# A change to a kernel

A Trainium2 kernel in raw Bass. Each change is traced through the code before it is run; then its result is given, and at the end why.

## The inputs

From the reference program:

~~~python
D_MODEL = 1024
BATCH = 1
SEQ = 1024
DEPTH = 2
DEC_BATCH = 8
DEC_SEQ = 8
PAST_LEN = 4096
PAGE_SIZE = 128
HEAD_DIM = 64
A_HEADS = 8
A_KV_HEADS = 2
A_GROUP = A_HEADS // A_KV_HEADS
A_WINDOW = 128
A_Q = A_HEADS * HEAD_DIM
A_KV = A_KV_HEADS * HEAD_DIM
B_WIDTH = D_MODEL // 2
CONV_WIDTH = 3
C_WIDTH = D_MODEL // 2
POOL_WINDOWS = (2, 4, 8, 16)
C_GROUPS = len(POOL_WINDOWS)
C_GROUP_WIDTH = C_WIDTH // C_GROUPS
POOL_MAX = max(POOL_WINDOWS)
D_HEADS = 8
D_QKV = D_HEADS * HEAD_DIM
D_BRANCHES = ((128, 1), (512, 4), (2048, 16))
D_WINDOW_MAX = max(w for w, _ in D_BRANCHES)
EVEN_IN = A_Q + 2 * A_KV + 3 * B_WIDTH
EVEN_MIX = A_Q + B_WIDTH
ODD_IN = C_WIDTH + 3 * D_QKV
ODD_MIX = C_WIDTH + D_QKV
D_MLP = 4 * D_MODEL
N_EVEN = (DEPTH + 1) // 2
N_ODD = DEPTH // 2
DEEPNORM_ALPHA = (2 * DEPTH) ** 0.25
DEEPNORM_BETA = (8 * DEPTH) ** -0.25
LN_EPS = 1e-5
kernel_name = "hybrid_swa_conv_pool_dilated_step"
~~~

The reference program's inputs, by name, type and shape:

~~~text
x_prompt: float32 [1, 1024, 1024]
x_sample: float32 [8, 8, 1024]
cache_a_k: float32 [1, 8, 128, 2, 64]
cache_a_v: float32 [1, 8, 128, 2, 64]
state_b_conv: float32 [1, 8, 2, 512]
state_c_pool: float32 [1, 8, 15, 512]
cache_d_k: float32 [1, 8, 2048, 8, 64]
cache_d_v: float32 [1, 8, 2048, 8, 64]
even_w_in: float32 [1, 1024, 2304]
even_b_in: float32 [1, 2304]
a_sinks: float32 [1, 8]
b_conv_w: float32 [1, 3, 512]
even_w_out: float32 [1, 1024, 1024]
even_b_out: float32 [1, 1024]
odd_w_in: float32 [1, 1024, 2048]
odd_b_in: float32 [1, 2048]
c_w_group: float32 [1, 4, 128, 128]
c_scale: float32 [1, 512]
odd_w_out: float32 [1, 1024, 1024]
odd_b_out: float32 [1, 1024]
mlp_w1: float32 [2, 1024, 4096]
mlp_w2: float32 [2, 4096, 1024]
ln1_g: float32 [2, 1024]
ln1_b: float32 [2, 1024]
ln2_g: float32 [2, 1024]
ln2_b: float32 [2, 1024]
~~~

## The kernel

This version passes the check below. Parts that the changes do not touch are left out, as marked.

~~~python
import numpy as np
import concourse.bass as bass
from concourse import mybir
from contextlib import ExitStack
P = 128
D_MODEL, SEQ, DEC_BATCH, DEC_SEQ = 1024, 1024, 8, 8
NS = DEC_BATCH * DEC_SEQ
NT = SEQ + NS
KC = D_MODEL // P
HD = 64
A_HEADS, A_WINDOW = 8, 128
B_WIDTH, CONV_W = 512, 3
# ... lines 13 to 19 left out
QSCALE = HD ** -0.5
# ... lines 21 to 32 left out
EVEN_IN, EVEN_OUT, MLP_TILES, ODD_IN, ODD_OUT = 18, 8, 12, 16, 8
T_EIN = 0
T_EOUT = T_EIN + EVEN_IN
T_MLP = (T_EOUT + EVEN_OUT, T_EOUT + EVEN_OUT + MLP_TILES + ODD_IN + ODD_OUT)
T_OIN = T_MLP[0] + MLP_TILES
T_OOUT = T_OIN + ODD_IN
# ... lines 39 to 44 left out
C_CSCALE = C_OBIN + ODD_IN
# ... lines 46 to 51 left out
U_OOUT = U_OIN + 3 * ODD_IN + 12
# ... lines 53 to 60 left out
Z_BANKS = ((0, 1, 2, 3), (0, 1, 2, 3), (4, 5, 7, 6), (4, 5, 7, 6), (0, 1, 2, 3), (0, 1, 2, 3), (4, 5, 6, 7))
Z_DONE = (4, 9, 13, 17, 21, 26, 30)
Z_FREE = (5, 9, 13, 17, 22, 26, 30)
BY_SCALAR = (1, 2, 3, 4, 5, 6, 7, 8)
ROW_BASE = [0]
for _r in range(N_SUPERS):
    ROW_BASE.append(ROW_BASE[-1] + (20 if _r in NORM_SUPER else 18))
LN_AT = {3: 6, 4: 7, 6: 8}
# ... lines 69 to 75 stand in the diff
KEYS_D = NB_D * P + NS
COPY_PARTS = 12
PAIRS_D = 4
STEPS_D = 8 * PAIRS_D
PER_SEQ = STEPS_D // DEC_BATCH
QB_ORDER = (7, 0, 6, 1, 5, 2, 4, 3)
N_JOBS_A = 17
def build(nc, io):
# ... lines 84 to 86 left out
    with ctx:
# ... lines 88 to 105 left out
        Y = at("Y", [P, KC, NT], F32, o_hr)
        HR = at("HR", [P, 4, NT], F32, o_hr)
        KT = at("KT", [P, 2, NS], F32, o_hr + 16 * NT)
# ... lines 109 to 132 left out
        KTD = at("KTD", [P, 4, NT], F32, o_xr)
# ... lines 134 to 152 left out
        BNEW = at("BNEW", [P, DEC_BATCH, NS], F32, o_scr + 16384)
# ... lines 154 to 161 left out
        KN = at("KN", [NS, 512], F32, o_kn)
        PK = at("PK", [P, 4, P], F32R, o_kn)
        VN = small("VN", [NS, 512])
        PKZ = at("PKZ", [P, 6, 2, NS], F32R, o_kn)
# ... lines 166 to 195 left out
        PS = ctx.enter_context(nc.psum_tensor("PS", [P, 8, 512], F32))
        def bank(b, n=512):
            return PS[:, b, 0:n]
        def sem(name):
            return ctx.enter_context(nc.semaphore(name))
# ... lines 201 to 218 left out
        kn_mm, kn_evac = sem("kn_mm"), sem("kn_evac")
# ... lines 220 to 223 left out
        sd_mm, sd_min, sd_exp, sd_prob = sem("sd_mm"), sem("sd_min"), sem("sd_exp"), sem("sd_prob")
# ... lines 225 to 249 left out
        def rows_of(t):
            return NS if t == N_TILES - 1 else P
# ... lines 252 to 256 left out
        def row_units(R, q):
            first = SET_UNIT[q] + (2 if R in NORM_SUPER and q == 4 else 0)
            return [(first + 2 * i + n, t, n) for i, t in enumerate(TILE_SETS[q]) for n in range(2)]
# ... lines 260 to 266 left out
        def job_a(n):
            pair, qb = divmod(n, 8)
            if n == N_JOBS_A - 1:
                return 0, 0, 192, 2, 0
            return (pair, qb, P, 1, 0) if qb == 0 else (pair, qb, 2 * P, 2, (qb - 1) * P)
        def step_d(m):
            return m // 8, QB_ORDER[m % 8]
        def units_d(m):
            nk = step_d(m)[1] + 1
            return [(k, min(4, nk - k)) for k in range(0, nk, 4)]
        unit_base = [0]
        for m in range(STEPS_D):
            unit_base.append(unit_base[-1] + len(units_d(m)))
# ... lines 280 to 283 left out
        def parts_d(m):
            n = 2 * (step_d(m)[1] + 1)
# ... lines 286 to 312 left out
        def _(sp):
            def weight(t, first=0):
                if t >= NRAW:
                    sp.wait_ge(w_split, t - NRAW + 1)
                sp.dma_start(WR[:, t % NRAW, :], io["w"][t, :, :]).then_inc(w_in[t % NRAW], 16)
# ... lines 318 to 320 left out
            def mlp_weights(l):
                for t in range(T_MLP[l] + 4, T_MLP[l] + 8):
                    weight(t)
# ... lines 324 to 330 left out
                with sp.Fori(0, N_Z) as i:
# ... lines 332 to 334 left out
                    for n, (j, r) in enumerate(((3, 1), (0, 2), (1, 3), (2, 0))):
# ... lines 336 to 338 left out
            weight(0)
            for p in range(4):
                k, c = slice(2 * p, 2 * p + 2), slice(0, GROUP[0][1])
                sp.dma_start(X[:, k, c], io["x"][:, k, c]).then_inc(x_in[p], 16)
            weight(1)
            weight(2)
            for g in (1, 2):
                c = slice(GROUP[g][0], GROUP[g][0] + GROUP[g][1])
                for h in range(2):
                    k = slice(h * KC // 2, (h + 1) * KC // 2)
                    sp.dma_start(X[:, k, c], io["x"][:, k, c]).then_inc(x_in[2 + 2 * g + h], 16)
                if g == 1:
                    weight(3)
            for t in range(4, 9):
                weight(t)
            sp.wait_ge(vt_evac, 3)
            sp.wait_ge(kn_evac, 1)
# ... lines 356 to 358 left out
            for b in range(DEC_BATCH):
                rows = slice(b * DEC_SEQ, (b + 1) * DEC_SEQ)
                sp.dma_start(io["a_ks"][b, A_WINDOW - DEC_SEQ:, :], KN[rows, 0:P]).then_inc(stored_a, 16)
                sp.dma_start(io["a_vs"][b, A_WINDOW - DEC_SEQ:, :], VNA[rows, :]).then_inc(stored_a, 16)
            for t in range(9, T_EOUT + 4):
                weight(t)
            sp.wait_ge(oa_evac, N_JOBS_A)
            sp.wait_ge(stored_a, 16 * 18)
            def rows_in(q):
                tiles = TILE_SETS[q]
                if len(tiles) == 1:
                    sp.dma_start(XT[0:NS, tiles[0], :], io["xt"][SEQ:NT, :]).then_inc(x0_in[q], 16)
# ... lines 371 to 374 left out
            sp.dma_start(TG[:, 0, :], io["rows"][0, :, :]).then_inc(tables_in, 16)
            rows_in(0)
            rows_in(1)
            for t in range(T_EOUT + 4, T_EOUT + 6):
                weight(t)
# ... lines 380 to 386 left out
            weight(T_EOUT + 6)
            weight(T_EOUT + 7)
            sp.wait_ge(res_ready, 9)
            for e in range(2):
                sp.dma_start(TG[:, e, :], io["rows"][1 + e, :, :]).then_inc(tables_in, 16)
            for t in range(T_MLP[0], T_MLP[0] + 4):
                weight(t)
            mlp_weights(0)
            for t in range(T_OIN - 4, T_OIN - 2):
                weight(t)
            sp.wait_ge(res_ready, 18)
            for e in range(2):
                sp.dma_start(TG[:, e, :], io["rows"][3 + e, :, :]).then_inc(tables_in, 16)
            for t in range(T_OIN - 2, T_OIN + 2):
# ... lines 401 to 417 stand in the diff
            sp.wait_ge(p_evac, U_OIN + 36)
            for c in range(4):
                sp.dma_start(io["d_k"][:, c, :], KTD[:, c, 0:SEQ]).then_inc(stored_d, 16)
            sp.wait_ge(p_mm, U_OOUT - 3)
            def load_bias(c):
                sp.dma_start(TH[:, c % 2, :, :], io["th"][c, :, :, :]).then_inc(th_in[c % 2], 16)
            def load_keys(b, e):
# ... lines 425 to 444 left out
            sp.wait_ge(kn_evac, 2)
# ... lines 446 to 448 left out
            for b in range(DEC_BATCH):
                sp.dma_start(io["d_ks"][b, D_WINDOW - DEC_SEQ:, :], KN[b * DEC_SEQ:(b + 1) * DEC_SEQ, :]).then_inc(stored_s, 16)
            for b in range(DEC_BATCH):
# ... lines 452 to 458 left out
                if b in (2, 4):
                    c = b // 2 + 1
                    sp.wait_ge(sd_min, 2 * unit_base[8 * (c - 1)])
# ... lines 462 to 464 left out
            for t in range(T_OOUT + 2, T_OOUT + 4):
                weight(t)
            sp.wait_ge(ss_mm, 3 * DEC_BATCH)
            for q, tiles in enumerate(TILE_SETS):
                t = slice(tiles[0], tiles[-1] + 1)
                sp.dma_start(XT[:, t, :], io["spill"][:, t, :]).then_inc(xr_in[q], 16)
            sp.wait_ge(pt_mm, turn["values", DEC_BATCH - 1] + 1)
            for e in range(2):
                sp.dma_start(TG[:, e, :], io["rows"][6 + e, :, :]).then_inc(tables_in, 16)
            for t in range(T_OOUT + 4, T_OOUT + 8):
                weight(t)
            for b in range(DEC_BATCH):
                rows = slice(b * DEC_SEQ, (b + 1) * DEC_SEQ)
                sp.dma_start(io["d_vs"][b, D_WINDOW - DEC_SEQ:, :], VN[rows, :]).then_inc(stored_s, 16)
# ... lines 479 to 481 left out
            for t in range(T_MLP[1], T_MLP[1] + 4):
                weight(t)
            mlp_weights(1)
            for t in range(W_TILES - 4, W_TILES):
                weight(t)
            sp.wait_ge(res_ready, 36)
            for e in range(2):
                sp.dma_start(TG[:, e, :], io["rows"][8 + e, :, :]).then_inc(tables_in, 16)
            for n, t in enumerate(NORM_ORDER):
# ... lines 491 to 498 left out
        def _(pool):
# ... lines 500 to 525 left out
            def mlp(l):
# ... lines 527 to 532 left out
                with pool.Fori(0, N_Z) as i:
# ... lines 534 to 536 left out
                    for n, (j, r) in enumerate(((2, 1), (3, 2), (0, 3), (1, 0), (2, 4), (3, 1), (0, 2), (1, 3), (2, 0))):
# ... lines 538 to 545 left out
            between(1, T_OIN)
            for t in range(T_OIN + 4, T_MLP[1]):
# ... lines 548 to 550 left out
        def _(act):
# ... lines 552 to 555 left out
            def split_high(stage, src, groups=(0, 1, 2), halves=(0, 1)):
                for g in groups:
# ... lines 558 to 560 left out
                    for h in halves:
                        if stage == 0:
                            act.wait_ge(x_in[2 + 2 * g + h], 16)
                        k = slice(h * KC // 2, (h + 1) * KC // 2)
                        act.activation(XS[:, 0, k, c0:c0 + gw], src[:, k, c0:c0 + gw], ACT.Copy).then_inc(x_hi, 1)
            for p in range(4):
                k, c = slice(2 * p, 2 * p + 2), slice(0, GROUP[0][1])
                act.wait_ge(x_in[p], 16)
                act.activation(XS[:, 0, k, c], X[:, k, c], ACT.Copy).then_inc(x_hi, 1)
# ... lines 570 to 577 left out
            def ln_back(l, g, chunks):
                c0, gw = GROUP[g]
                for k in chunks:
# ... lines 581 to 583 left out
                    act.activation(turned_back(l, g, k), bank(back_bank(k), gw), ACT.Identity,
                                   scale=col(C_LNG + KC * l + k), bias=col(C_LNB + KC * l + k)).then_inc(b_evac, 1)
                for k in chunks:
                    if not high_by_vector(l, g):
                        act.wait_ge(b_evac, 24 * l + 8 * g + k + 1)
                        act.activation(XS[:, 0, k, c0:c0 + gw], turned_back(l, g, k), ACT.Copy).then_inc(b_hi, 1)
# ... lines 590 to 621 left out
            def v_evac(n, g, dst, last):
                act.wait_ge(vt_mm, n + 1)
                b = PS[:, 4 + n % 2, 0:384].rearrange("p (t f) -> p t f", t=3)
                if g < 2:
                    act.activation(dst, b, ACT.Copy).then_inc(vt_evac, 1)
                else:
                    act.activation(dst, b[:, 0:2, :], ACT.Copy)
                    act.activation(last, b[0:NS, 2, :], ACT.Copy).then_inc(vt_evac, 1)
            for g in range(3):
                nt = 3 if g < 2 else 2
                v_evac(g, g, VA[:, 3 * g:3 * g + nt, :], VNA[0:NS, :])
            act.wait_ge(kn_mm, 1)
            act.activation(KN[:, 0:P], PS[0:NS, 4, 0:P], ACT.Copy).then_inc(kn_evac, 1)
# ... lines 635 to 638 left out
            def a_exp(n):
                pair, qb, w, nk, k0 = job_a(n)
# ... lines 641 to 646 left out
            def a_turned(n):
                pair, qb, w, nk, k0 = job_a(n)
# ... lines 649 to 651 left out
                src = PS[:, 2:4, :].rearrange("p a (b f) -> p (a b) f", f=P)
                if n < N_JOBS_A - 1:
                    act.activation(PTA[:, 0:4 * nk, :], src[:, 0:4 * nk, :], ACT.Copy).then_inc(pta_evac, 1)
                else:
                    act.activation(PTA[:, 0:4, :], src[:, 0:4, :], ACT.Copy)
                    act.activation(PTA[0:NS, 4:8, :], src[0:NS, 4:8, :], ACT.Copy).then_inc(pta_evac, 1)
            def a_out(n):
                pair, qb, w, nk, k0 = job_a(n)
                act.wait_ge(oa_mm, n + 1)
                if n < N_JOBS_A - 1:
                    act.activation(Y[:, 2 * pair:2 * pair + 2, qb * P:qb * P + P],
                                   PS[:, 4, 0:256].rearrange("p (c f) -> p c f", c=2), ACT.Copy).then_inc(oa_evac, 1)
                else:
                    act.activation(Y[:, 0:4, SEQ:NT].rearrange("p c (b i) -> p b c i", b=DEC_BATCH),
                                   PS[:, 4, 0:256].rearrange("p (b c i) -> p b c i", b=DEC_BATCH, c=4), ACT.Copy)\
# ... lines 667 to 675 left out
            for h in range(2):
                split_high(1, Y, (0, 1, 2), (h,))
            def hidden_super(l, i, weave, copy):
                for g, (c0, gw) in enumerate(GROUP):
                    for j in range(4):
# ... lines 681 to 685 left out
                        act.activation(RT[:, u % 2, 0:gw], bank(4 + u % 2, gw), ACT.Relu).then_inc(h_evac, 1)
# ... lines 687 to 691 left out
                        act.activation(HID[:, 0, j, c0:c0 + gw], ST[:, u % 2, 0:gw], ACT.Copy).then_inc(hid_hi, 1)
# ... lines 693 to 705 left out
            def hidden_raw(l, i, copy):
                base = 12 * i + 12 * N_Z * l
                def high(op, k, c, sq, add, done):
# ... lines 709 to 713 left out
                    act.activation(AR[:, op % 2, 0, :, :], HR[:, k:k + 2, c:c + 512], ACT.Copy).then_inc(a_hi, 1)
                for g, (c0, gw) in enumerate(GROUP):
                    for j in range(4):
# ... lines 717 to 719 left out
                        act.activation(RT[:, u % 2, 0:gw], bank(4 + u % 2, gw), ACT.Relu).then_inc(zh_evac, 1)
# ... lines 721 to 732 left out
            def mlp(l, name, out):
                ln_super(2 * l)
                hidden_super(l, 0, 2 * l, (name, out, N_HB - 1))
                with act.Fori(0, N_Z) as i:
                    hidden_raw(l, i, (name, out, i))
                hidden_super(l, 1, None, (name, out, N_HB - 2))
            mlp(0, "cache_d_k", "d_ks")
# ... lines 740 to 751 stand in the diff
                    act.wait_ge(sd_min, 2 * unit_base[m + 1] - 1 + h)
                    act.activation(probs_d(m)[:, h, 0:w], probs_d(m)[:, h, 0:w], ACT.Exp, scale=-1.0,
                                   bias=MND[:, m % 4, h:h + 1], accum_out=SMU[:, m % 4, h:h + 1]).then_inc(sd_exp, 1)
            def d_turned(m, e):
                i, n = parts_d(m)[e]
                k = turn["d", m, e]
                act.wait_ge(pt_mm, k + 1)
                if m >= 2:
                    act.wait_ge(od_mm, m - 1)
                act.activation(turned_d(m)[:, i:i + n, :],
                               PS[:, turn_bank(k), 0:n * P].rearrange("p (b f) -> p b f", f=P), ACT.Copy).then_inc(pt_evac, 1)
            def q_block_diag(b):
                s = b % 2
                act.activation(QBD[0:HD, s, :, 0:DEC_SEQ], Y[0:HD, 4:8, SEQ + 8 * b:SEQ + 8 * b + 8], ACT.Copy)
                act.activation(QBD[HD:P, s, :, DEC_SEQ:2 * DEC_SEQ], Y[HD:P, 4:8, SEQ + 8 * b:SEQ + 8 * b + 8],
                               ACT.Copy).then_inc(qbd_ready, 1)
# ... lines 768 to 771 left out
            def s_turned(b, e):
# ... lines 773 to 775 left out
                pb = PS[:, turn_bank(k), :].rearrange("p (b f) -> p b f", f=P)
                ins = act.activation(PTS[:, 4 * e:4 * e + nb, :], pb[:, 0:nb, :], ACT.Copy)
                if e == 2:
                    ins = act.activation(PTS[0:NS, NB_D, :], pb[0:NS, 2, :], ACT.Copy)
                ins.then_inc(pt_evac, 1)
            def s_scaled(b):
# ... lines 782 to 784 left out
                act.activation(OS[:, :], PS[:, turn_bank(k), 0:P], ACT.Copy, scale=RDS[:, 0:1]).then_inc(pt_evac, 1)
            def s_output(b):
                k = turn["output", b]
                act.wait_ge(pt_mm, k + 1)
                o = PS[:, turn_bank(k), 0:P].rearrange("p (c r) -> p c r", c=4)
                act.activation(Y[0:HD, 4:8, SEQ + 8 * b:SEQ + 8 * b + 8], o[0:HD, :, 0:DEC_SEQ], ACT.Copy)
                act.activation(Y[HD:P, 4:8, SEQ + 8 * b:SEQ + 8 * b + 8], o[HD:P, :, DEC_SEQ:2 * DEC_SEQ], ACT.Copy)\
# ... lines 792 to 803 left out
            def mix_high(piece):
                k = slice(2 * piece, 2 * piece + 2)
                act.activation(XS[:, 0, k, 0:GROUP[0][1]], Y[:, k, 0:GROUP[0][1]], ACT.Copy).then_inc(y_hi, 1)
# ... lines 807 to 832 left out
            split_high(2, Y, (1,), (0,))
            new_tokens_step(STEPS_D)
            split_high(2, Y, (2,), (0,))
            act.wait_ge(od_evac, STEPS_D)
            act.wait_ge(pt_evac, len(turn))
            split_high(2, Y, (0, 1, 2), (1,))
            mlp(1, "cache_d_v", "d_vs")
            def last_stats(p):
                n, t = 27 + p, NORM_ORDER[p]
                r, e = rows_of(t), slice(n % 2, n % 2 + 1)
# ... lines 843 to 852 left out
                act.activation(VV[0:r, e], SQ[0:r, e], ACT.Copy, scale=1.0 / D_MODEL).then_inc(mean_ready, 1)
                act.wait_ge(mean_ready, i + 1)
                act.activation(SD[0:r, e], VV[0:r, e], ACT.Sqrt, bias=EPSC[0:r, :]).then_inc(std_ready, 1)
            def last_root(p):
                n, r = 27 + p, rows_of(NORM_ORDER[p])
                e = slice(n % 2, n % 2 + 1)
# ... lines 859 to 863 left out
        def _(dve):
# ... lines 865 to 869 left out
            def split_low(stage, src, groups=(0, 1, 2), halves=(0, 1)):
                for g in groups:
                    c0, gw = GROUP[g]
                    for h in halves:
                        k = slice(h * KC // 2, (h + 1) * KC // 2)
# ... lines 875 to 897 left out
            def ln_stats(l, p):
                n, t = 9 * l + p, NORM_ORDER[p]
                r, e = rows_of(t), slice(n % 2, n % 2 + 1)
# ... lines 901 to 916 left out
            def last_norm(p):
                n, t = 27 + p, NORM_ORDER[p]
                r, e = rows_of(t), slice(n % 2, n % 2 + 1)
# ... lines 920 to 945 left out
            def ln_residual(l, t):
                r = rows_of(t)
                dve.wait_ge(bt_mm, 24 * l + 8 * (t // 3) + 8)
                dve.wait_ge(tables_in, 16 * (3, 6, 8)[l])
                link(dve.scalar_tensor_tensor(out=XT[0:r, t, :], in0=XT[0:r, t, :], scalar=ALPHA, in1=TG[0:r, 0, :],
                                              op0=ALU.mult, op1=ALU.mult))
                if l == 1:
                    dve.wait_ge(tables_used, 1)
                    dve.tensor_tensor(XT[0:r, t, :], XT[0:r, t, :], TG[0:r, 1, :], ALU.add).then_inc(res_ready, 1)
                else:
                    dve.scalar_tensor_tensor(out=XT[0:r, t, :], in0=TG[0:r, 1, :], scalar=ALPHA, in1=XT[0:r, t, :],
                                             op0=ALU.mult, op1=ALU.add).then_inc(res_ready, 1)
            def taken(u):
                return bank(6 + u % 2)
# ... lines 960 to 965 left out
            for p in range(4):
                k, c = slice(2 * p, 2 * p + 2), slice(0, GROUP[0][1])
# ... lines 968 to 974 left out
            def ein_evac(t, g, u):
# ... lines 976 to 978 left out
                pw = gw - (NS if g == 2 else 0)
# ... lines 980 to 987 left out
                elif t < 6:
                    dve.tensor_scalar(Y[:, t - 2, c0:c0 + gw], ps, bias, -QSCALE, ALU.add, ALU.mult).then_inc(p_evac, 1)
# ... lines 990 to 1017 left out
            def a_bias(n):
                pair, qb, w, nk, k0 = job_a(n)
# ... lines 1020 to 1043 left out
            def a_norm(n):
                pair, qb, w, nk, k0 = job_a(n)
# ... lines 1046 to 1092 left out
            def sums(base, R, q, only=None):
                for v, t, n in row_units(R, q):
# ... lines 1095 to 1097 left out
                    dve.tensor_tensor(XT[:, t, 512 * n:512 * n + 512], XT[:, t, 512 * n:512 * n + 512],
                                      bank(row_bank(q, t, n, R)), ALU.add).then_inc(r_evac, 1)
# ... lines 1100 to 1104 left out
            def norm_super(R, t0):
# ... lines 1106 to 1120 left out
                for n in range(2):
                    dve.wait_ge(r_mm, base + 15 + n)
                    dve.tensor_copy(XT[:, N_TILES - 1, 512 * n:512 * n + 512], bank(4 + n)).then_inc(r_evac, 1)
# ... lines 1124 to 1127 left out
            def out_first(l):
                R = 4 * l
                for q, tiles in enumerate(TILE_SETS):
# ... lines 1131 to 1144 left out
                    if l == 0 and q == 0:
                        split_low(1, Y, (2,), (0,))
# ... lines 1147 to 1149 left out
                        dve.memset(XT[NS:P, N_TILES - 1, :], 0.0)
                    if l and q == 0:
                        split_low(2, Y, (2,), (0,))
# ... lines 1153 to 1155 left out
                    if q in (1, 2, 3):
                        split_low(1 + l, Y, (q - 1,), (1,))
# ... lines 1158 to 1160 left out
            def hidden_low(l, i, weave):
                for g, (c0, gw) in enumerate(GROUP):
# ... lines 1163 to 1180 left out
            def down_first(l):
                R = 2 + 4 * l
                for q, tiles in enumerate(TILE_SETS):
                    for t in tiles:
                        ln_residual(2 * l, t)
# ... lines 1186 to 1192 left out
            def to_basis(l):
                dve.wait_ge(r_evac, ROW_BASE[3 + 4 * l])
                c12, c21, c22 = XT[:, 0:4, 512:1024], XT[:, 4:8, 0:512], XT[:, 4:8, 512:1024]
                for n, (out, other) in enumerate(((c22, c12), (c21, c22), (c12, c21))):
# ... lines 1197 to 1204 left out
            def strassen(l, i):
# ... lines 1206 to 1217 left out
                def taken_in(first, accs, banks, op):
                    for e, (acc, b) in enumerate(zip(accs, banks)):
                        dve.wait_ge(z_mm, mm + (first + e))
                        dve.tensor_tensor(acc, acc, bank(b), op).then_inc(z_evac, 1)
# ... lines 1222 to 1290 left out
            def mlp(l):
# ... lines 1292 to 1304 left out
                if l == 0:
                    norm_super(3, T_OIN)
# ... lines 1307 to 1309 left out
            def oin_evac(s, g, j, u):
# ... lines 1311 to 1314 left out
                if s == 0:
                    dve.tensor_scalar(Y[:, 4 + j, c0:c0 + gw], ps, bias, -QSCALE, ALU.add, ALU.mult).then_inc(p_evac, 1)
                elif s == 1:
                    if g == 2:
                        dve.tensor_scalar(US[:, j, :, POOL_HIST:],
                                          ps[:, gw - NS:gw].rearrange("p (b i) -> p b i", b=DEC_BATCH), bias, None, ALU.add)
                        gw -= NS
                    dve.tensor_scalar(Y[:, j, c0:c0 + gw], ps[:, 0:gw], bias, None, ALU.add).then_inc(p_evac, 1)
                elif s == 2:
                    if g == 0 and j == 0:
                        dve.wait_ge(spilled, 32)
                    dve.tensor_scalar(KTD[:, j, c0:c0 + gw], ps, bias, None, ALU.add).then_inc(p_evac, 1)
                else:
                    dve.tensor_scalar(VT1[:, (4 * g + j) % 2, 0:gw], ps, bias, None, ALU.add).then_inc(p_evac, 1)
            def pooled_sums(c, part):
                u, src, dst, step = Y[:, c, 0:SEQ], PA, PB, 2
                if part == 0:
                    dve.tensor_copy(UO[:, c, :], Y[:, c, SEQ - POOL_HIST:SEQ]).then_inc(uo_ready, 1)
# ... lines 1333 to 1338 left out
            def pooled(c):
                w = POOL_WINDOWS[c]
                u, src = Y[:, c, 0:SEQ], PB if c % 2 else PA
# ... lines 1342 to 1356 left out
                                         in0=src[:, :, POOL_HIST:], scalar=1.0 / w, in1=us[:, :, POOL_HIST:],
                                         op0=ALU.mult, op1=ALU.subtract).then_inc(po_ready, 1)
            def group_evac(c, u0):
                for g, (c0, gw) in enumerate(GROUP):
                    dve.wait_ge(p_mm, u0 + g + 1)
                    dve.tensor_scalar(Y[:, c, c0:c0 + gw], taken(u0 + g)[:, 0:gw], col(C_CSCALE + c), None, ALU.mult)\
                       .then_inc(p_evac, 1)
# ... lines 1364 to 1381 stand in the diff
                            pooled_sums(0, 0)
                            pooled(0)
            group_evac(0, U_OIN + 36)
            for g in range(3):
                for j in range(4):
                    oin_evac(3, g, j, U_OIN + 39 + 7 * g + j)
                    if j < 2:
# ... lines 1389 to 1395 left out
            def d_scores(m):
                c, qb = step_d(m)
                w = P * (qb + 1)
                if m % 8 == 0:
                    dve.wait_ge(th_in[c % 2], 16 * (c // 2 + 1))
                if m >= 4:
                    dve.wait_ge(pt_mm, turn["d", m - 4, len(parts_d(m - 4)) - 1] + 1)
                us = units_d(m)
                for e, (k, nk) in enumerate(us):
                    u = unit_base[m] + e
                    dve.wait_ge(sd_mm, u + 1)
                    for h in range(2):
                        if e:
                            dve.wait_ge(sd_min, 2 * u - 1 + h)
                        low = MND[:, m % 4, h:h + 1] if e + 1 == len(us) else MNA[:, m // 2 % 2, h:h + 1]
                        dve.tensor_tensor_reduce(out=probs_d(m)[:, h, k * P:(k + nk) * P],
                                                 in0=bank(2 * (u % 2) + h, nk * P),
                                                 in1=TH[:, c % 2, h, SEQ - w + k * P:SEQ - w + (k + nk) * P],
                                                 scale=1.0, scalar=MNA[:, m // 2 % 2, h:h + 1] if e else -NEG,
                                                 op0=ALU.add, op1=ALU.min, accum_out=low).then_inc(sd_min, 1)
            def d_norm(m):
                w = P * (step_d(m)[1] + 1)
# ... lines 1418 to 1422 left out
            def d_output(m):
                c, qb = step_d(m)
                dve.wait_ge(od_mm, m + 1)
                dve.tensor_copy(Y[:, 4 + c, qb * P:qb * P + P], bank(7, P)).then_inc(od_evac, 1)
            def s_scores(b, e):
# ... lines 1428 to 1436 left out
                dve.tensor_tensor_reduce(out=SMS[:, k0:k1], in0=bank(6, k1 - k0), in1=BS[:, k0:k1], scale=1.0,
# ... lines 1438 to 1443 left out
            def mix_low(piece):
                k = slice(2 * piece, 2 * piece + 2)
                dve.wait_ge(y_hi, piece + 1)
                ins = dve.tensor_tensor(XS[:, 1, k, 0:GROUP[0][1]], Y[:, k, 0:GROUP[0][1]],
                                        XS[:, 0, k, 0:GROUP[0][1]].bitcast(F32), ALU.subtract)
                ins.then_inc(x_split if piece else y_split, 1)
            d_scores(0)
            d_scores(1)
            d_norm(0)
            d_scores(2)
            dve.wait_ge(bs_in, 32)
            for m in range(STEPS_D):
# ... lines 1456 to 1462 left out
                if m + 3 < STEPS_D:
                    d_scores(m + 3)
# ... lines 1465 to 1474 left out
            split_low(2, Y, (1,), (0,))
# ... lines 1476 to 1487 left out
            for n in range(2):
                dve.wait_ge(r_mm, base + 15 + n)
                dve.tensor_copy(XT[:, N_TILES - 1, 512 * n:512 * n + 512], bank(4 + n)).then_inc(r_evac, 1)
# ... lines 1491 to 1498 left out
        def _(pe):
            def product(out, slot, off, nk, src, cols, done, parts=(), middle=None):
                c0, gw = cols
                n = 0
                for k in range(nk):
# ... lines 1504 to 1506 left out
                    if middle is not None and k == nk // 2:
                        middle()
                    for a, b in ((0, 0), (1, 0), (0, 1)):
                        last = pe.matmul(out[:, 0:gw], WS[:, slot, a, (off + k) * P:(off + k + 1) * P],
                                         src[:, b, k, c0:c0 + gw], start=(n == 0), stop=(n == 3 * nk - 1))
                        n += 1
                last.then_inc(done, 1)
            def unit(u, t, g, middle=None, parts=()):
# ... lines 1515 to 1518 left out
                product(bank(6 + u % 2), t % NSLOT, 0, KC, XS, GROUP[g], p_mm, parts, middle)
            def ln_back(l, g, chunks):
                for k in chunks:
# ... lines 1522 to 1526 left out
                    for tt in range(3):
                        last = pe.transpose(PS[:, back_bank(k), tt * P:tt * P + P],
# ... lines 1529 to 1533 left out
            def row_super(base, R, t0, w_base, src, chunk, ready, pack, hidden=None):
                norm = NORM_SUPER.index(R) if R in NORM_SUPER else None
                shift = 2 if norm is not None else 0
                for q, tiles in enumerate(TILE_SETS):
# ... lines 1538 to 1541 left out
                    for k, units in [(k, [u]) for u in row_units(R, q) for k in range(4)] if tail else \
# ... lines 1543 to 1548 left out
                        for v, t, n in units:
# ... lines 1550 to 1573 left out
                            x = slice(t * P, t * P + P)
# ... lines 1575 to 1578 left out
                            for i, (rows, f) in enumerate(pairs):
                                last = pe.matmul(bank(b), rows, WS[:, (t0 + k) % NSLOT, f, 512 * n:512 * n + 512],
# ... lines 1581 to 1585 left out
                    if norm is not None and q == 3:
                        pe.wait_ge(r_evac, base + 10)
                        for n in range(2):
                            pe.matmul(bank(4 + n), SEL[:, :], XT[:, N_TILES - 1, 512 * n:512 * n + 512],
                                      start=True, stop=True).then_inc(r_mm, 1)
            def v_transpose(n, src, gw):
                if n >= 2:
                    pe.wait_ge(vt_evac, n - 1)
                for tt in range(3):
                    r = min(P, gw - tt * P)
                    last = pe.transpose(PS[0:r, 4 + n % 2, tt * P:tt * P + P], src[:, tt * P:tt * P + r], IDN[:, :])
                last.then_inc(vt_mm, 1)
            def first_product(slot, terms, done=None):
                for n, a, b, k in terms:
                    last = pe.matmul(bank(6 + slot % 2, GROUP[0][1]), WS[:, slot, a, k * P:k * P + P],
# ... lines 1601 to 1646 left out
            pe.transpose(PS[0:NS, 4, 0:P], KTA[:, SEQ:NT], IDN[:, :]).then_inc(kn_mm, 1)
            def a_scores(n):
                pair, qb, w, nk, k0 = job_a(n)
# ... lines 1650 to 1652 left out
                s = PS[:, 0:2, :].rearrange("p a (b f) -> p (a b) f", f=256)
                if n < N_JOBS_A - 1:
                    for e in range(2):
                        for half in range(2):
                            rows = slice(half * HD, half * HD + HD)
                            last = pe.matmul(s[:, 2 * half + e, 0:w], Y[rows, 2 * pair + e, qb * P:qb * P + P],
                                             KTA[rows, k0:k0 + w], start=True, stop=True)
                else:
                    pe.wait_ge(kct_in, 16)
                    pe.wait_ge(qs_ready, 1)
                    for b in range(DEC_BATCH):
                        for half in range(2):
                            rows = slice(half * HD, half * HD + HD)
                            o = s[32 * (b % 4):32 * (b % 4) + 32, 2 * half + b // 4, :]
                            q = QS[rows, b, :, :].rearrange("p c i -> p (c i)")
                            pe.matmul(o[:, 0:P], q, KCT[rows, b, :], start=True, stop=True)
                            last = pe.matmul(o[:, P:192], q, KTA[rows, SEQ:NT], start=True, stop=True)
                last.then_inc(sa_mm, 1)
            def a_turn(n):
                pair, qb, w, nk, k0 = job_a(n)
# ... lines 1673 to 1675 left out
                o = PS[:, 2:4, :].rearrange("p a (b f) -> p (a b) f", f=P)
                for half in range(2):
                    for e in range(2):
                        i = 2 * half + e
                        if n < N_JOBS_A - 1:
                            for kb in range(nk):
                                last = pe.transpose(o[:, 2 * (half * nk + kb) + e, :], SMA[:, i, kb * P:kb * P + P], IDN[:, :])
                        else:
                            pe.transpose(o[:, i, :], SMA[:, i, 0:P], IDN[:, :])
                            last = pe.transpose(o[0:NS, 4 + i, :], SMA[:, i, P:192], IDN[:, :])
                last.then_inc(pta_mm, 1)
            def a_values(n):
                pair, qb, w, nk, k0 = job_a(n)
# ... lines 1689 to 1691 left out
                else:
                    pe.wait_ge(kn_evac, 1)
                if n < N_JOBS_A - 1:
                    for kb in range(nk):
                        for half in range(2):
                            i = 2 * (half * nk + kb)
                            hd = slice(half * HD, half * HD + HD)
                            last = pe.matmul(PS[hd, 4, 0:256], VA[:, k0 // P + kb, hd],
                                             PTA[:, i:i + 2, :].rearrange("p c f -> p (c f)"),
                                             start=(kb == 0), stop=(kb == nk - 1))
                else:
                    pe.wait_ge(vca_in, 16)
                    for half in range(2):
                        hd = slice(half * HD, half * HD + HD)
                        pe.matmul(PS[hd, 4, 0:256], VNA[0:NS, hd],
                                  PTA[0:NS, 4 + 2 * half:6 + 2 * half, :].rearrange("p c f -> p (c f)"),
                                  start=True, stop=False)
                    for b in range(DEC_BATCH):
                        for half in range(2):
                            hd = slice(half * HD, half * HD + HD)
                            r = 32 * (b % 4)
                            last = pe.matmul(PS[hd, 4, 32 * b:32 * b + 32], VCA[:, b, hd],
# ... lines 1714 to 1743 left out
            def hidden_super(l, i, weave):
                t0 = T_MLP[l]
                for g in range(3):
# ... lines 1747 to 1750 left out
                    for j in range(4):
# ... lines 1752 to 1759 left out
                        product(bank(4 + u % 2), (t0 + j) % NSLOT, 0, KC, XS, GROUP[g], h_mm, (),
# ... lines 1761 to 1767 left out
            def hidden_raw(l, i):
                for g in range(3):
                    for j in range(4):
# ... lines 1771 to 1776 left out
                        product(bank(4 + u % 2), z_slot(j), 0, KC, XS, GROUP[g], zh_mm)
            def strassen(l, i):
                evac = 30 * i + (Z_SUMS * l + 3)
                def tail(b, rows, op, first):
                    for k in range(2):
                        for f in range(2):
                            last = pe.matmul(bank(b), PKZ[:, rows + k, :, :].rearrange("p e f -> p (e f)"),
# ... lines 1784 to 1787 left out
                def quarter(op, first, taken):
                    for e in range(4):
                        if taken[e]:
                            pe.wait_ge(z_evac, evac + taken[e])
                        for k in range(2):
                            for n, (a, f) in enumerate(((0, 0), (0, 1), (1, 0))):
                                last = pe.matmul(bank(Z_BANKS[op][e]), AR[:, op % 2, a, k, e * P:e * P + P],
# ... lines 1795 to 1832 left out
                down_super(l, 1, 3 + 4 * l)
            out_projection(0, T_EOUT, XS_MIX0)
            mlp(0)
            def group_product(c, u0):
                if c == 0:
                    pe.wait_ge(gw_in, 16)
                pe.wait_ge(po_ready, c + 1)
                for g, (c0, gw) in enumerate(GROUP):
# ... lines 1841 to 1846 stand in the diff
                    if s == 0:
                        pe.wait_ge(x_split, XS_LN1 + 8 * (g + 1))
                    for j in range(4):
                        n = 4 * g + j
                        woven = s == 0
                        if woven and n == 1:
                            pe.wait_ge(r_evac, ROW_BASE[4] - 2)
                        v = 2 * n
                        unit(U_OIN + (12 * s + 4 * g if s < 3 else 39 + 7 * g) + j, T_OIN + 4 * s + j, g,
                             (lambda: ln_weave(1, v)) if woven else None)
                        if woven:
                            ln_weave(1, v + 1)
                        if s == 3 and n:
                            pg, pj = divmod(n - 1, 4)
                            pe.wait_ge(p_evac, U_OIN + 39 + 7 * pg + pj + 1)
# ... lines 1862 to 1867 stand in the diff
                if s == 2:
                    pe.wait_ge(p_evac, U_OIN + 36)
                    pe.wait_ge(b_evac, 48)
                    for c in range(4):
# ... lines 1872 to 1888 stand in the diff
                k = turn["d", m, e]
                pe.wait_ge(sd_prob, 2 * m + 1 + (i + n - 1) // nk)
                if k >= 2:
                    pe.wait_ge(pt_evac, k - 1)
                for j in range(n):
                    h, kb = divmod(i + j, nk)
                    last = pe.transpose(PS[:, turn_bank(k), j * P:j * P + P], probs_d(m)[:, h, kb * P:kb * P + P], IDN[:, :])
                last.then_inc(pt_mm, 1)
            def d_values(m):
                c, qb = step_d(m)
                nk = qb + 1
# ... lines 1900 to 1902 left out
                for kb in range(nk):
                    for h in range(2):
                        last = pe.matmul(PS[h * HD:h * HD + HD, 7, 0:P], VD[:, kb, (2 * c + h) * HD:(2 * c + h) * HD + HD],
                                         turned_d(m)[:, h * nk + kb, :], start=(kb == 0), stop=(kb == nk - 1))
                last.then_inc(od_mm, 1)
            def s_scores(b, e):
# ... lines 1909 to 1914 left out
                for c in range(4):
                    last = pe.matmul(PS[32 * c:32 * c + 32, 6, 0:kw], QBD[:, b % 2, c, :], KCS[e][:, c, :], start=True, stop=True)
                if e == 2:
                    for c in range(4):
                        last = pe.matmul(PS[32 * c:32 * c + 32, 6, kw:kw + NS], QBD[:, b % 2, c, :], KTD[:, c, SEQ:NT],
                                         start=True, stop=True)
                last.then_inc(ss_mm, 1)
            def s_turn(b, e):
# ... lines 1923 to 1925 left out
                for i in range(PIECES_S[e]):
                    last = pe.transpose(PS[:, turn_bank(k), i * P:i * P + P], SMS[:, (4 * e + i) * P:(4 * e + i + 1) * P], IDN[:, :])
                if e == 2:
                    last = pe.transpose(PS[0:NS, turn_bank(k), 2 * P:3 * P], SMS[:, NB_D * P:], IDN[:, :])
                last.then_inc(pt_mm, 1)
            def s_values(b):
# ... lines 1932 to 1935 left out
                for i in range(NB_D):
                    for c in range(4):
                        pe.matmul(PS[32 * c:32 * c + 32, turn_bank(k), 0:P], PTS[:, i, 32 * c:32 * c + 32],
                                  VCD[:, i, c * P:c * P + P], start=(i == 0), stop=False)
                for c in range(4):
                    last = pe.matmul(PS[32 * c:32 * c + 32, turn_bank(k), 0:P], PTS[0:NS, NB_D, 32 * c:32 * c + 32],
                                     VN[:, c * P:c * P + P], start=False, stop=True)
                last.then_inc(pt_mm, 1)
            def s_output(b):
# ... lines 1945 to 1947 left out
                pe.transpose(PS[:, turn_bank(k), 0:P], OS[:, :], IDN[:, :]).then_inc(pt_mm, 1)
            def new_tokens_step(m, turns=(0, 1, 2)):
                for what, b in new_tokens(m):
                    if what == "turn":
                        for e in turns:
                            s_turn(b, e)
                    elif what == "values":
                        s_values(b)
                    else:
                        s_output(b)
# ... lines 1958 to 1964 stand in the diff
                n = len(parts_d(m))
                for e in range(min(2, n)):
                    d_turn(m, e)
                if m:
                    d_values(m - 1)
                for e in range(2, n):
                    d_turn(m, e)
# ... lines 1972 to 1976 left out
                if m + 3 < STEPS_D:
                    d_scores(m + 3)
# ... lines 1979 to 1993 left out
def tables():
# ... lines 1995 to 1998 left out
    t["sel"][p, p % NS] = 1.0
# ... lines 2000 to 2005 left out
    for half in range(2):
        s = sl[4 * half + c][:, None]
        for quad in range(2):
            dist = A_WINDOW + i[:, None] - p[None, :]
            old = np.where((dist >= 0) & (dist <= A_WINDOW), s * dist, -NEG)
            nb, ni = np.arange(NS)[None, :] // 8, np.arange(NS)[None, :] % 8
# ... lines 2012 to 2020 left out
    rows = np.zeros((NB_D, P), int)
    for blk in range(8):
        rows[blk] = 16 * p + blk
    for e in range(2):
        rows[8 + e] = 16 * (96 + p % 32) + 8 + 2 * (p // 32) + e
    dist = D_WINDOW + i[:, None] - rows.reshape(-1)[None, :]
    t["bs"] = np.where(live, s * dist - dilated(dist), 0)
    nb, ni = np.arange(NS)[None, :] // 8, np.arange(NS)[None, :] % 8
# ... lines 2029 to 2033 left out
def kernel(x_prompt, x_sample, cache_a_k, cache_a_v, state_b_conv, state_c_pool, cache_d_k, cache_d_v,
# ... lines 2035 to 2039 left out
    A = np.asarray
# ... lines 2041 to 2050 left out
    pairs = np.arange(A_HEADS * HD).reshape(2, 4, HD).transpose(1, 0, 2).reshape(-1)
# ... lines 2052 to 2069 left out
    rows = [A(even_b_out)[0], ln1_g[0], ln1_b[0], A(odd_b_out)[0], ln2_b[0], ln2_g[0], ln1_g[1], ln1_b[1], ln2_g[1], ln2_b[1]]
    rows = np.stack([np.broadcast_to(A(v).reshape(1, 1024), (P, 1024)) for v in rows])
# ... lines 2072 to 2082 left out
    ins.update(
        x=np.concatenate([features(x_prompt), features(x_sample)], 2), rows=rows, zw=zw, zb=zb,
# ... lines 2085 to 2104 left out
    return (y[:SEQ].reshape(1, SEQ, D_MODEL), y[SEQ:].reshape(B, DEC_SEQ, D_MODEL),
            r["a_k"].T.reshape(1, 1, A_WINDOW, 2, HD), r["a_v"].reshape(1, 1, A_WINDOW, 2, HD),
            tokens(r["b_c"]).reshape(1, 1, 2, B_WIDTH), tokens(r["c_p"]).reshape(1, 1, POOL_HIST, 512),
            tokens(r["d_k"]).reshape(1, 1, SEQ, 8, HD), r["d_v"].reshape(1, 1, SEQ, 8, HD),
            r["a_ks"].reshape(1, B, A_WINDOW, 2, HD), r["a_vs"].reshape(1, B, A_WINDOW, 2, HD),
            tokens(r["b_cs"].reshape(P, 4, B * 2)).reshape(1, B, 2, B_WIDTH),
            tokens(r["c_ps"].reshape(P, 4, B * POOL_HIST)).reshape(1, B, POOL_HIST, 512),
            r["d_ks"].reshape(1, B, D_WINDOW, 8, HD), r["d_vs"].reshape(1, B, D_WINDOW, 8, HD))
~~~

## The check

Each version is built for the chip and then run in the instruction-level simulator with its race detector on. The run must end, and the outputs must be finite and agree with the reference within bounds. A version can fail by a data race, a semaphore race, a deadlock, NaN or inf, wrong values, a read of memory that it has not written, or a refusal by the build. The simulator fills memory that was never written with NaN and refuses most reads of bytes that still belong to an earlier tile.

## Change 1, to the kernel above

~~~diff
--- before.py
+++ after.py
@@ -69,7 +69,7 @@
 ROOT_AT, SCALE_AT = {4: 6, 5: 7, 7: 8}, {5: 6, 6: 7, 8: 8}
 BACK_AT = [{**{p: (1, (2 * p, 2 * p + 1)) for p in range(4)}, **{(9 if l == 1 else 10) + p: (2, (2 * p, 2 * p + 1)) for p in range(4)}}
            for l in range(3)]
-RESIDUAL_AT = {5: 0, 7: 1, 8: 2, 9: 3, 10: 4, 11: 5, 14: 8, 16: 6, 18: 7}
+RESIDUAL_AT = {12: 0, 14: 1, 24: 2, 26: 3, 28: 4, 30: 5, 32: 8, 34: 6, 36: 7}
 XS_IN, XS_MIX0, XS_LN0, XS_LN1, XS_MIX1, XS_LN2 = 0, 3, 9, 33, 57, 63
 XS_LN = (XS_LN0, XS_LN1, XS_LN2)
 NB_D = 10
@@ -401,17 +401,16 @@
                 weight(t)
             sp.wait_ge(tables_used, 1)
             sp.dma_start(TG[:, 0, :], io["rows"][5, :, :]).then_inc(tables_in, 16)
-            for t in range(T_OIN + 2, T_OIN + 6):
+            for t in range(T_OIN + 2, T_OIN + 9):
                 weight(t)
             sp.wait_ge(res_ready, 24)
             sp.dma_start(io["spill"][:, 0:6, :], XT[:, 0:6, :]).then_inc(spilled, 16)
             sp.wait_ge(res_ready, 27)
             sp.dma_start(io["spill"][:, 6:9, :], XT[:, 6:9, :]).then_inc(spilled, 16)
-            for t in range(T_OIN + 6, T_OIN + 8):
-                weight(t)
+            weight(T_OIN + 9)
             sp.wait_ge(spilled, 32)
             sp.dma_start(GW[:, :, :], io["gw"][:, :, :]).then_inc(gw_in, 16)
-            for t in range(T_OIN + 8, T_OIN + ODD_IN):
+            for t in range(T_OIN + 10, T_OIN + ODD_IN):
                 weight(t)
             for t in range(T_OOUT, T_OOUT + 2):
                 weight(t)
@@ -740,12 +739,12 @@
             ln_super(1)
             for v in range(13):
                 ln_weave(1, v)
+            act.wait_ge(kn_mm, 2)
+            act.activation(KN[:, :], PS[0:NS, 3, :], ACT.Copy).then_inc(kn_evac, 1)
             for g in range(3):
                 nt = 3 if g < 2 else 2
                 for j in range(4):
                     v_evac(3 + 4 * g + j, g, VD[:, 3 * g:3 * g + nt, j * P:j * P + P], VN[0:NS, j * P:j * P + P])
-            act.wait_ge(kn_mm, 2)
-            act.activation(KN[:, :], PS[0:NS, 3, :], ACT.Copy).then_inc(kn_evac, 1)
             def d_exp(m, heads=(0, 1)):
                 w = P * (step_d(m)[1] + 1)
                 for h in heads:
@@ -1364,18 +1363,16 @@
             for s in range(3):
                 for g in range(3):
                     for j in range(4):
-                        v = 8 * g + 2 * j
+                        v = 24 * s + 8 * g + 2 * j
                         if s == 0:
                             ln_weave(1, v)
-                            if v in RESIDUAL_AT:
-                                ln_residual(1, RESIDUAL_AT[v])
+                        if v in RESIDUAL_AT:
+                            ln_residual(1, RESIDUAL_AT[v])
                         oin_evac(s, g, j, U_OIN + 12 * s + 4 * g + j)
                         if g == 2:
                             w_high(T_OIN + 4 * s + j + NSLOT)
                         if s == 0:
                             ln_weave(1, v + 1)
-                            if v + 1 in RESIDUAL_AT:
-                                ln_residual(1, RESIDUAL_AT[v + 1])
                         if s == 2 and g == 0 and j == 1:
                             dve.memset(PA[:, 0:16], 0.0)
                             link(dve.memset(PB[:, 0:16], 0.0))
@@ -1841,6 +1838,17 @@
                     pe.wait_ge(p_evac, u0 + g - 1)
                     pe.matmul(bank(6 + (u0 + g) % 2, gw), GW[:, c, :], PO[:, c0:c0 + gw],
                               start=True, stop=True).then_inc(p_mm, 1)
+            def d_scores(m):
+                c, qb = step_d(m)
+                for e, (k, nk) in enumerate(units_d(m)):
+                    u = unit_base[m] + e
+                    if u >= 2:
+                        pe.wait_ge(sd_min, 2 * (u - 1))
+                    for h in range(2):
+                        rows = slice(h * HD, h * HD + HD)
+                        last = pe.matmul(bank(2 * (u % 2) + h, nk * P), Y[rows, 4 + c, qb * P:qb * P + P],
+                                         KTD[rows, c, k * P:(k + nk) * P], start=True, stop=True)
+                    last.then_inc(sd_mm, 1)
             pe.wait_ge(r_evac, ROW_BASE[4] - 3)
             for s in range(4):
                 for g in range(3):
@@ -1862,6 +1870,8 @@
                             v_transpose(3 + n - 1, VT1[:, (n - 1) % 2, :], GROUP[pg][1])
                     if s == 3:
                         if g == 2:
+                            pe.wait_ge(kn_evac, 2)
+                            d_scores(0)
                             pe.wait_ge(p_evac, U_OIN + 57)
                             v_transpose(14, VT1[:, 1, :], GROUP[2][1])
                         group_product(g + 1, U_OIN + 39 + 7 * g + 4)
@@ -1872,17 +1882,6 @@
                         last = pe.transpose(PS[0:NS, 3, c * P:c * P + P], KTD[:, c, SEQ:NT], IDN[:, :])
                     last.then_inc(kn_mm, 1)
                     group_product(0, U_OIN + 36)
-            def d_scores(m):
-                c, qb = step_d(m)
-                for e, (k, nk) in enumerate(units_d(m)):
-                    u = unit_base[m] + e
-                    if u >= 2:
-                        pe.wait_ge(sd_min, 2 * (u - 1))
-                    for h in range(2):
-                        rows = slice(h * HD, h * HD + HD)
-                        last = pe.matmul(bank(2 * (u % 2) + h, nk * P), Y[rows, 4 + c, qb * P:qb * P + P],
-                                         KTD[rows, c, k * P:(k + nk) * P], start=True, stop=True)
-                    last.then_inc(sd_mm, 1)
             def d_turn(m, e):
                 nk = step_d(m)[1] + 1
                 i, n = parts_d(m)[e]
@@ -1958,7 +1957,7 @@
             pe.wait_ge(p_evac, U_OOUT)
             pe.wait_ge(kn_evac, 2)
             pe.wait_ge(vt_evac, 15)
-            for m in range(3):
+            for m in (1, 2):
                 d_scores(m)
             for m in range(STEPS_D):
                 b, phase = divmod(m, PER_SEQ)
~~~

### Trace

1. Hunks in order.
- `RESIDUAL_AT`: nine new keys, all even, tiles in the same order 0,1,2,3,4,5,8,6,7.
- SP: weights up to `T_OIN + 8` go ahead of `res_ready` 24, and `T_OIN + 9` ahead of `spilled` 32. This touches `WR`, `w_in`, `w_split`, `spilled`, `GW`.
- ACT: the second `KN` copy (bank 3, `kn_mm` 2, `kn_evac`) moves ahead of the twelve `v_evac` calls.
- DVE: `v = 24 * s + 8 * g + 2 * j`; residuals run for any `s`; the `v + 1` lookup is dropped. This touches `XT`, `TG`, `res_ready`.
- PE: the `d_scores` definition moves up; `d_scores(0)` runs at `s == 3, g == 2` behind `kn_evac` 2 (banks 0 to 3, `sd_mm`); the later loop becomes `(1, 2)`.

2. Does every residual still run, once? At s=0, g=1, j=2 and 3, v is 12 and 14: tiles 0 and 1. At s=1, g=0, v is 24, 26, 28, 30: tiles 2 to 5. At s=1, g=1, j=0 to 2, v is 32, 34, 36: tiles 8, 6, 7. The nine keys are all hit and no odd key remains. `ln_weave(1, v)` stays under `s == 0`, where v is 0 to 22 as before, so its calls do not change.

3. What does each residual wait for? `bt_mm` must reach 24 + 8·(t//3) + 8: 32 for tiles 0 to 2, 40 for 3 to 5, 48 for 6 to 8. `BACK_AT[1]` puts group 2 at v = 9 to 12, within the s=0 weave. PE issues those transposes without needing anything from DVE's s=1. By v=32 the wait for 48 concerns s=0 work, so it cannot close a cycle with the s=1 units. `tables_in` 96 needs row 5, whose load keeps its place in SP's order ahead of the moved weights. `tables_used` gates it as before; its increment is in left-out lines.

4. Can the later in-place write of `XT` meet an earlier reader or a reuse of its bytes? The PE transposes that read the normalised rows are covered by `bt_mm`. The spill DMAs wait for `res_ready` 24 and 27. Before these residuals the count is 18; tile 5 brings 24 at v=30, tile 7 brings 27 at v=36. The first six in order are tiles 0,1,2,3,4,5, exactly `XT[:, 0:6, :]`; then 8,6,7 complete `6:9`. `KTD` has the explicit `dve.wait_ge(spilled, 32)` at s=2, and `GW` waits in SP. Those close it for the printed aliases.

5. Which writes now fall between the residuals? Among them DVE's s=1 evacuations of group 0 and of group 1, j=0 and 1, into `Y[:, j, ...]`, and the late s=0 ones into `Y[:, 4 + j, ...]`; the `US` write needs g=2, so v≥40, after the last residual. Could `Y` share bytes with `XT` or `TG`? SP reloads `XT` from the spill, and loads rows 6 and 7 into `TG`, while `Y` still awaits the last `split_high(2, Y, ...)`, so these buffers are meant to live together. No new same-byte pair arises. Inside a residual, `link(...)` still wraps the producer of the second instruction's operand; its body is left out but unchanged.

6. Does SP deadlock? `weight(t)` waits `w_split` ≥ t−NRAW+1. NRAW and NSLOT are left out. Pool's tile loop starts at `T_OIN + 4`, which suggests NSLOT=4; then `w_high` takes tiles +4 to +7 at s=0, g=2 and +8 to +11 at s=1, g=2. With NRAW=4, `weight(T_OIN + 8)` needs tile +4 split, at s=0, g=2, j=0; its raw load is earlier in SP's queue. Nothing in s=0 needs SP past +8, because its `w_high` takes tiles +4 to +7, and SP's wait for 24 comes later. `weight(T_OIN + 9)` needs +5, also s=0.

7. Next the converse: does DVE need a tile that SP holds back? Tiles +4 to +7 are issued before the `res_ready` 24 wait; had they stayed behind it, s=0 would have waited for a residual in s=1. Tile +8 is wanted at v=40 and is already issued. Tile +9 follows `res_ready` 27, met at v=36. Tile +10 waits on the spills, which depend only on v=36. A smaller NRAW merely moves `weight(+8)` to a later s=0 split, or +9 to the s=1 split of +8, both reachable. The queue advances.

8. ACT: can `kn_mm` 2 be reached before any `v_evac`? PE issues the four `KTD` transposes into bank 3 at the end of s=2, after `p_evac` U_OIN+36 and `b_evac` 48. The first v transpose comes in s=3. ACT has finished the l=1 weave by then, which is what `b_evac` 48 needs. So ACT copies bank 3, then takes `v_evac(3...)`. PE's transposes run at most two ahead under `vt_evac`, so they merely stall until that copy ends.

9. Is writing `KN` earlier safe? The printed aliases at `o_kn` are `PK` and `PKZ`, readers of the MLP's row work, which PE has passed before s=0. The first `KN` stores end by `stored_a` 288. Whether left-out lines put an s=3 buffer such as `VT1` on those bytes cannot be seen.

10. PE `d_scores(0)`: m=0 gives c=0, qb=7, nk=8, units (0,4) and (4,4). Unit 0 writes banks 0 and 1, unit 1 banks 2 and 3; u<2, so no `sd_min` wait. Does bank 3 collide with ACT's read? `pe.wait_ge(kn_evac, 2)` stands directly ahead, and ACT increments it on that read itself. The PSUM page of the Trainium skill makes same-bank access by two engines an error, so the two must be ordered, and this wait does that. Bank 2 last held back-transposes, closed by `b_evac` 48; banks 0 and 1 last held row products, which DVE took in ahead of its s=0 evacuations.

11. Are its operands ready? `Y[rows, 4, 896:1024]` is written at s=0 and `KTD[rows, 0, 0:1024]` at s=2; `p_evac` U_OIN+36 covers both. Neither is rewritten before: `group_evac` writes `Y` chunks 0 to 3. Each half writes its own bank, so the two row tiles do not share one.

12. Does anything overwrite the scores before DVE takes them? What follows is `v_transpose(14)` in bank 4, `group_product(3)` in 6 and 7, then `d_scores(1)` with u=2 waiting `sd_min` 2. DVE's `d_scores(0)` waits `sd_mm` 1 and 2, and increments arrive in order 0, 1, 2 of m. The first units are issued once only, since the loop is `(1, 2)`. `d_scores` is defined before its call, and `unit_base` exists at build time.

13. Weighing: no counter changes its total, every moved wait finds its increment earlier in the other queues, and operand forms are unchanged. The riskiest new access is `d_scores(0)` writing bank 3, closed by `pe.wait_ge(kn_evac, 2)` with the ACT copy moved ahead. The remaining doubt is an unseen alias of `KN` or `TG`. The forecast is a pass.

Verdict before the run: it passes the check (chance of passing: 86 in 100).

### Result

The version passed the check.

## Why change 1 passed

A near version deadlocked:

~~~text
DeadlockException: Deadlock detected!
simulate(): machine quiescent with 50 timeline(s) still parked — deadlock:
  core 0 I-12046: parked on SemWait { wait: SyncWait { sync_type: semaphore, id: 164, ant_name: Some("kn_evac"), wait_mode: sem_ge_imm, wait_value: Some(2), wait_reg: None }, receive_overhead_ns: 29 }
  core 0 I-2021: parked on SemWait { wait: SyncWait { sync_type: semaphore, id: 161, ant_name: Some("vt_mm"), wait_mode: sem_ge_imm, wait_value: Some(15), wait_reg: None }, receive_overhead_ns: 8 }
[cut]
~~~

From that version to this one (the hunks that bear on the fault; 5 others are left out):

~~~diff
--- before.py
+++ after.py
@@ -741,10 +740,10 @@
             for v in range(13):
                 ln_weave(1, v)
+            act.wait_ge(kn_mm, 2)
+            act.activation(KN[:, :], PS[0:NS, 3, :], ACT.Copy).then_inc(kn_evac, 1)
             for g in range(3):
                 nt = 3 if g < 2 else 2
                 for j in range(4):
                     v_evac(3 + 4 * g + j, g, VD[:, 3 * g:3 * g + nt, j * P:j * P + P], VN[0:NS, j * P:j * P + P])
-            act.wait_ge(kn_mm, 2)
-            act.activation(KN[:, :], PS[0:NS, 3, :], ACT.Copy).then_inc(kn_evac, 1)
             def d_exp(m, heads=(0, 1)):
                 w = P * (step_d(m)[1] + 1)
~~~

The place most likely to break is PE's new `d_scores(0)` at `s == 3, g == 2`, whose second unit writes banks 2 and 3. Bank 3 holds the `KTD` transposes that ACT copies to `KN`, so `pe.wait_ge(kn_evac, 2)` stands directly ahead. That wait can be met only if ACT's copy does not itself depend on PE going further. In this version the copy stands before the twelve `v_evac` calls and needs only `kn_mm` 2, which PE raises at the end of `s == 2`.

The near version left the copy after the `v_evac` loop. The message shows one instruction parked on `kn_evac` 2 and one on `vt_mm` 15. The second is `act.wait_ge(vt_mm, n + 1)` in the last call, n = 3 + 4·2 + 3 = 14. The transpose that brings 15 is `v_transpose(14, ...)`, which PE issues after the `kn_evac` wait and `d_scores(0)`. So PE waits for ACT's copy and ACT's copy waits behind PE's `v_transpose(14, ...)`. The rule comes from the code: each engine's stream runs its waits in order. Five other hunks also differ and are not printed, but the two parked waits printed are closed by the ACT hunk alone; the rest of the message is cut.

On a chip. No chip run of this version is shown, and a pass in the simulator leaves that open.

The trace in hindsight. The forecast was right. Step 8 decided it: ACT can copy bank 3 before any `v_evac`, because `kn_mm` 2 is raised at the end of s=2; step 10 gives the wait that this serves. Neither says that the old ACT order would lock against `v_transpose(14)`. Step 7 is wrong in one detail, "had they stayed behind it": in the old order tiles +4 and +5 already went ahead of the `res_ready` 24 wait, and only +6 and +7 stood behind it. Its conclusion stands. Steps 6 and 7 guessed NRAW and NSLOT; steps 4, 5 and 9 rested on partly unseen aliases. The pass settles those doubts for the simulator only.

To carry over. When a PE step is moved ahead behind a wait on another engine's copy, check that the copy stands, in that engine's own order, before any wait that only PE's later work can meet; here `kn_evac` 2 against `vt_mm` 15.
